# A change to a kernel

A Trainium2 kernel in Tile. Each change is traced through the code before it is run; then its result is given, and at the end why.

## The inputs

From the reference program:

~~~python
D_MODEL = 2048
BATCH = 1
SEQ = 256
DEPTH = 1
CHUNK = 64
Q_BLOCK = 128
N_MEM = 256
SB_HEADS = 8
SB_HEAD_DIM = 128
DSA_HEADS = 8
DSA_HEAD_DIM = 128
IDX_HEADS = 8
IDX_HEAD_DIM = 64
DSA_TOPK_MAX = 256
MEM_HEADS = 4
MEM_HEAD_DIM = 256
N_BRANCH = 3
SB_W = SB_HEADS * SB_HEAD_DIM
DSA_W = DSA_HEADS * DSA_HEAD_DIM
MEM_W = MEM_HEADS * MEM_HEAD_DIM
BRANCH_WIDTH = 1024
IDX_Q_W = IDX_HEADS * IDX_HEAD_DIM
GATE_W = N_BRANCH * D_MODEL
D_IN = 3 * SB_W + 3 * DSA_W + MEM_W + IDX_Q_W + IDX_HEAD_DIM + IDX_HEADS + GATE_W
D_FF = 5504
CONV_WIDTH = 3
ROPE_THETA = 10000.0
NORM_EPS = 1e-6
kernel_name = "hybrid_sb_dsa_mem_convffn_block"
_drawn_inputs = setup_inputs
def setup_inputs(seed: int = 0) -> dict:
    key = jax.random.key(seed)
    ks = jax.random.split(key, 20)
    f32 = jnp.float32
    nrm = lambda k, shape, s: jax.random.normal(k, shape, f32) * s
    gain = lambda k, shape: 1.0 + 0.02 * jax.random.normal(k, shape, f32)
    offset = jax.random.randint(ks[2], (BATCH, 1), 0, 64, dtype=jnp.int32) * CHUNK
    positions = offset + jnp.arange(SEQ, dtype=jnp.int32)[None, :]
    return {
        "x": nrm(ks[0], (BATCH, SEQ, D_MODEL), 1.0),
        "mem": nrm(ks[1], (BATCH, N_MEM, D_MODEL), 1.0),
        "positions": positions,
        "attn_norm": gain(ks[3], (DEPTH, D_MODEL)),
        "mem_norm": gain(ks[4], (DEPTH, D_MODEL)),
        "w_in": nrm(ks[5], (DEPTH, D_MODEL, D_IN), D_MODEL ** -0.5),
        "b_gate": nrm(ks[6], (DEPTH, GATE_W), 0.02),
        "dsa_q_norm": gain(ks[7], (DEPTH, DSA_HEAD_DIM)),
        "dsa_k_norm": gain(ks[8], (DEPTH, DSA_HEAD_DIM)),
        "mem_q_norm": gain(ks[9], (DEPTH, MEM_HEAD_DIM)),
        "mem_k_norm": gain(ks[10], (DEPTH, MEM_HEAD_DIM)),
        "w_mem_kv": nrm(ks[11], (DEPTH, D_MODEL, 2 * MEM_W), D_MODEL ** -0.5),
        "w_branch": nrm(ks[12], (DEPTH, N_BRANCH, BRANCH_WIDTH, D_MODEL), BRANCH_WIDTH ** -0.5),
        "w_out": nrm(ks[13], (DEPTH, D_MODEL, D_MODEL), D_MODEL ** -0.5),
        "ffn_norm": gain(ks[14], (DEPTH, D_MODEL)),
        "w_up": nrm(ks[15], (DEPTH, D_MODEL, 2 * D_FF), D_MODEL ** -0.5),
        "conv_w": nrm(ks[16], (DEPTH, CONV_WIDTH, 2 * D_FF), CONV_WIDTH ** -0.5),
        "conv_b": nrm(ks[17], (DEPTH, 2 * D_FF), 0.02),
        "w_down": nrm(ks[18], (DEPTH, D_FF, D_MODEL), D_FF ** -0.5),
    }
def setup_inputs(seed=0):
    import zlib
    import numpy as np
    out = dict(_drawn_inputs(seed))
    spreads = {}
    factors = {'attn_norm': 3.13,
     'mem_norm': 8.0,
     'b_gate': 8.0,
     'dsa_q_norm': 8.0,
     'dsa_k_norm': 8.0,
     'mem_q_norm': 8.0,
     'mem_k_norm': 8.0,
     'ffn_norm': 3.916,
     'conv_b': 4.083}
    for name, (base, spread) in spreads.items():
        noise = np.random.default_rng([zlib.crc32(name.encode()), seed]).standard_normal(out[name].shape)
        drawn = base * np.exp(spread * noise) if base else spread * noise
        out[name] = __import__('jax').numpy.asarray(drawn.astype(out[name].dtype))
    for name, factor in factors.items():
        out[name] = (out[name] * factor).astype(out[name].dtype)
    return out
~~~

## The kernel

This version passes the check below. Parts that the changes do not touch are left out, as marked.

~~~python
import math
from contextlib import ExitStack
import concourse.bass as bass
import concourse.tile as tile
from concourse import mybir
from concourse.masks import make_identity
from concourse._compat import with_exitstack
F32 = mybir.dt.float32
F32R = mybir.dt.float32r
BF16 = mybir.dt.bfloat16
I32 = mybir.dt.int32
AF = mybir.ActivationFunctionType
ALU = mybir.AluOpType
AX = mybir.AxisListType
P = 128
D = 2048
T = 256
M = 256
KD = D // P
# ... lines 20 to 26 stand in the diff
ATTN_G, MEM_G, FFN_G, B_GATE, CONV_W, CONV_B, MQ_G, MK_G, N_PRM = 0, 16, 32, 48, 96, 354, 440, 442, 444
TWO_PI = 2.0 * math.pi
C1 = 3217.0 / 512.0
C2 = round((TWO_PI - C1) * 2.0 ** 27) / 2.0 ** 27
# ... lines 31 to 41 stand in the diff
    wraw = ctx.enter_context(tc.tile_pool(name="wraw", bufs=4))
# ... lines 43 to 88 stand in the diff
    nc.scalar.dma_start(pos_i, pos)
    inv_sb = const.tile([P, 96], F32, name="inv_sb")
    nc.scalar.dma_start(inv_sb, bcast_rows(inv, 96))
    gqk_sb = const.tile([P, 2, P], F32, name="gqk_sb")
    nc.scalar.dma_start(gqk_sb, bcast_rows(gqk, 2 * P))
    ident = const.tile([P, P], F32, name="ident")
    make_identity(nc, ident)
    ident_bf = const.tile([P, P], BF16, name="ident_bf")
    nc.gpsimd.tensor_copy(ident_bf, ident)
    smask = const.tile([P, P], BF16, name="smask")
    nc.gpsimd.memset(smask, 0.0)
    nc.gpsimd.affine_select(out=smask, in_=smask, compare_op=ALU.is_gt, fill=NEG, base=0,
                            pattern=[[1, P]], channel_multiplier=-1)
    tri_f = const.tile([P, 2, P], F32, name="tri_f")
    nc.gpsimd.memset(tri_f, -1.0)
    nc.gpsimd.affine_select(out=tri_f[:, 0, :], in_=tri_f[:, 0, :], compare_op=ALU.is_ge, fill=0.0, base=0,
                            pattern=[[-1, P]], channel_multiplier=1)
    tri = const.tile([P, 2, P], F32R, name="tri")
    nc.vector.tensor_copy(tri, tri_f)
    def col(i):
        return prm_sb[:, i:i + 1]
    hb = const.tile([P, 48], F32, name="hb")
    nc.vector.tensor_scalar_mul(hb, prm_sb[:, B_GATE:B_GATE + 48], 0.5)
    def rsqrt(pool, v, n):
        y = pool.tile([P, n], F32, name="rs_y")
        t = pool.tile([P, n], F32, name="rs_t")
        nc.vector.tensor_scalar(y.bitcast(I32), v.bitcast(I32), -0.5, 1597463007.0, op0=ALU.mult, op1=ALU.add)
        for _ in range(3):
            nc.vector.scalar_tensor_tensor(t, y, -0.5, v, op0=ALU.mult, op1=ALU.mult)
# ... lines 118 to 134 stand in the diff
        for tt in range(2):
            nc.tensor.transpose(pb[:, tt * P:(tt + 1) * P], r[:, tt:tt + 1].to_broadcast([P, P]), ident)
        o = pool.tile([P, T], F32, name=name)
# ... lines 138 to 164 stand in the diff
        mv = h8("mv").rearrange("p (m c) -> p m c", c=1024)
        def heads256(ps, g0, dst, b0, r=None, r2=None):
            for tt in range(2):
# ... lines 168 to 174 stand in the diff
                    nc.vector.tensor_scalar(v, ss, r2[:, tt:tt + 1], 1.0 / 256, op0=ALU.mult, op1=ALU.mult)
                    nc.vector.tensor_scalar_add(v, v, EPS)
                else:
                    nc.vector.tensor_scalar(v, ss, 1.0 / 256, EPS, op0=ALU.mult, op1=ALU.add)
                y = rsqrt(sp, v, 2)
                if r is not None:
# ... lines 181 to 187 stand in the diff
                    nc.tensor.transpose(pt[:, b * P:(b + 1) * P], nat[:, b * P:(b + 1) * P], ident)
                pv = pt.rearrange("p (h d t) -> p h d t", h=2, d=2)
# ... lines 190 to 215 stand in the diff
        def softmax_tail(e, seg, sums):
            r = sp.tile([P, 2], F32, name="rsum")
            nc.vector.reciprocal(r, sums)
            for tt, (a, b) in enumerate(seg):
                nc.vector.tensor_scalar(e[:, a:b], e[:, a:b], r[:, tt:tt + 1], None, op0=ALU.mult)
# ... lines 221 to 261 stand in the diff
        for tt in range(2):
            nc.vector.tensor_scalar(ang[:, tt * 96:(tt + 1) * 96], inv_sb, posf[:, tt:tt + 1], None, op0=ALU.mult)
        n_ = tp.tile([P, 192], F32, name="n_", bufs=1)
        nh = tp.tile([P, 192], F32, name="nh", bufs=1)
        nl = tp.tile([P, 192], F32, name="nl", bufs=1)
        nc.vector.tensor_scalar(n_, ang, 1.0 / TWO_PI, MAGIC, op0=ALU.mult, op1=ALU.add)
# ... lines 268 to 271 left out
        for c_, m_ in ((C1, nh), (C1, nl), (C2, nh), (C2, nl), (C3, n_)):
            nc.vector.scalar_tensor_tensor(ang, m_, -c_, ang, op0=ALU.mult, op1=ALU.add)
        sh, ch, ab = nh, nl, n_
        nc.scalar.activation(sh, ang, AF.Sin, scale=0.5)
# ... lines 276 to 284 left out
        for i, nm in enumerate(("q", "k")):
            tb = tp.tile([P, 2, 4, 64], F32, name="tab_" + nm, bufs=1)
            for tt in range(2):
                g1, g2 = gqk_sb[:, i, 0:64], gqk_sb[:, i, 64:128]
                nc.vector.tensor_mul(tb[:, tt, 0, :], g1, cs[:, tt, 0:64])
                nc.vector.tensor_mul(tb[:, tt, 1, :], g2, sn[:, tt, 0:64])
                nc.vector.tensor_mul(tb[:, tt, 2, :], g2, cs[:, tt, 0:64])
# ... lines 292 to 298 stand in the diff
            def v(i):
                return tmp[:, i, :w].rearrange("p (h d) -> p h d", d=half)
            x1, x2 = src[:, :, 0:half], src[:, :, half:2 * half]
            nc.vector.tensor_mul(v(0), x1, b(c1))
            nc.vector.tensor_mul(v(1), x2, b(s2))
            nc.vector.tensor_mul(v(2), x2, b(c2))
# ... lines 305 to 332 stand in the diff
            nc.scalar.activation(kz[:, :, tt * P:(tt + 1) * P], pt[:, :256].rearrange("p (z t) -> p z t", t=P), AF.Copy)
        dq = h8("dqT").rearrange("p (h t) -> p h t", t=T)
        dk = h8("dkT").rearrange("p (h t) -> p h t", t=T)
# ... lines 336 to 347 stand in the diff
                    y = rsqrt(sp, v, 4)
# ... lines 349 to 355 stand in the diff
                    for h in range(4):
                        nc.tensor.transpose(pt[:, h * P:(h + 1) * P], nat[:, h * P:(h + 1) * P], ident)
# ... lines 358 to 366 stand in the diff
            sc = tp.tile([P, T], F32, name="sc", bufs=1)
            per = 512 // nk
            for g in range(8 // per):
                pl = pa.tile([P, 512], F32, name="s", bufs=2)
                for j in range(per):
# ... lines 372 to 385 left out
            for r in range(TOPK // 8):
                m8 = sp.tile([P, 8], F32, name="m8")
                nc.vector.max(out=m8, in_=cur[:, :nk])
                nxt = tp.tile([P, T], F32, name="cur")
                nc.vector.match_replace(out=nxt[:, :nk], in_to_replace=m8, in_values=cur[:, :nk], imm_value=-3.4e38)
                cur = nxt
# ... lines 392 to 398 stand in the diff
            mm(pS[:, 0:128], dq[:, h, 0:P], dk[:, h, 0:P], True, True)
            mm(pS[:, 128:384], dq[:, h, P:T], dk[:, h, :], True, True)
            e = tp.tile([P, 512], F32, name="e")[:, :384]
            nc.vector.scalar_tensor_tensor(e, pS[:, :384], P ** -0.5, sel, op0=ALU.mult, op1=ALU.add)
            mx = sp.tile([P, 2], F32, name="mx")
# ... lines 404 to 406 left out
            sums = sp.tile([P, 2], F32, name="sums")
            for tt, (a, b) in enumerate(seg):
                nc.scalar.activation(e[:, a:b], e[:, a:b], AF.Exp, bias=mx[:, tt:tt + 1],
                                     accum_out=sums[:, tt:tt + 1])
            softmax_tail(e, seg, sums)
            pt = pa.tile([P, 512], F32, name="t")
            nc.tensor.transpose(pt[:, 0:128], e[:, 0:128], ident)
            nc.tensor.transpose(pt[:, 128:256], e[:, 128:256], ident)
            nc.tensor.transpose(pt[:, 256:384], e[:, 256:384], ident)
            pT = tp.tile([P, 512], F32, name="pT")
# ... lines 417 to 436 stand in the diff
            mm(pz[:, 256:384], sk[:, h, P:T], sq[:, h, P:T], False, False)
            mm(pz[:, 0:128], ident_bf, smask, False, False)
            mm(pz[:, 256:384], ident_bf, smask, False, True)
            az = tp.tile([P, 512], F32, name="e")[:, :384]
            nc.scalar.activation(az, pz[:, :384], AF.Abs)
# ... lines 442 to 444 left out
            ah = tp.tile([P, 384], F32R, name="ah")
            al = tp.tile([P, 384], F32R, name="al")
            nc.scalar.activation(ah, az, AF.Copy)
            nc.vector.tensor_sub(al, az, ah.bitcast(F32))
            for i, a_ in enumerate((ah, al)):
                mm(pz[:, 0:256], tri[:, 0, :], a_[:, 0:256], False, False)
                mm(pz[:, 128:256], tri[:, 1, :], a_[:, 256:384], False, False)
                mm(pz[:, 256:384], tri[:, 0, :], a_[:, 256:384], False, i == 1)
            pT = tp.tile([P, 512], F32, name="pT")
# ... lines 454 to 501 stand in the diff
                x2.append(xr)
            for q in range(2):
                pt = pa.tile([P, 2, T], F32, name="t")
                for k in range(2):
                    for tt in range(2):
                        nc.tensor.transpose(pt[:, k, tt * P:(tt + 1) * P],
# ... lines 508 to 516 stand in the diff
        r2 = rsqrt(const, v, 2)
        r2b = bcast_cols(const, r2, "r2b")
# ... lines 519 to 539 stand in the diff
                                         bias=col(CONV_B + blk))
                    nc.vector.scalar_tensor_tensor(cv[:, b, :], u[:, b, 1:T + 1], col(CONV_W + 86 + blk), cv[:, b, :],
                                                   op0=ALU.mult, op1=ALU.add)
                    nc.vector.scalar_tensor_tensor(cv[:, b, :], u[:, b, 0:T], col(CONV_W + blk), cv[:, b, :],
                                                   op0=ALU.mult, op1=ALU.add)
                conv.append(cv)
# ... lines 546 to 564 stand in the diff
    import concourse.bacc as bacc
    from concourse.bass_utils import run_bass_kernel_spmd
    c = np.ascontiguousarray
    x, mem, positions = np.asarray(x)[0], np.asarray(mem)[0], np.asarray(positions)[0]
# ... lines 569 to 583 stand in the diff
            for n in _ORDER]
    out = nc.dram_tensor("out_0", (T, D), F32, kind="ExternalOutput").ap()
    with tile.TileContext(nc) as tc:
        hybrid_block(tc, *args, out)
    r = run_bass_kernel_spmd(nc, [{f"in_{n}": a for n, a in arrays.items()}], core_ids=[0])
    return r.results[0]["out_0"].reshape(1, T, D)
~~~

## The check

Each version is built for the chip and then run in the instruction-level simulator with its race detector on. The run must end, and the outputs must be finite and agree with the reference within bounds. A version can fail by a data race, a semaphore race, a deadlock, NaN or inf, wrong values, a read of memory that it has not written, or a refusal by the build. The simulator fills memory that was never written with NaN and refuses most reads of bytes that still belong to an earlier tile. Tile gives a tile its slot at its first write; tiles of one tag take their slots in the order in which the code first writes them, while other ready work may be reordered; a deadlock over slots is found when the kernel is built. The race detector takes semaphore waits and drains, with what follows from them, as order. Queue order serves between TensorE's matmuls and transposes, except in the row-tile case below; on another engine it does not order a compute instruction's write after an earlier compute instruction's read, whatever the distance. It also counts as data races, when nothing orders them, two engines on one PSUM bank and 32-partition quadrant, reads included; two matmuls from different row tiles of one tiling mode into one bank and quadrant; and two Pool instructions in which different Q7 cores both read or both write the same 16 partitions, the cores being counted from each operand's start partition. A wait on an engine's compute instruction covers its earlier compute instructions. Most reads of SBUF or PSUM bytes last written under another tensor's name are refused, padding included.

## Change 1, to the kernel above

~~~diff
--- before.py
+++ after.py
@@ -20,7 +20,6 @@
 DFF = 5504
 NFF = DFF // P
 EPS = 1e-6
-KT = 2
 TOPK = 64
 CHUNK = 64
 QA, KA, VA, QB, KB, VB, QM, QI, GL = 0, 1024, 2048, 3072, 4096, 5120, 6144, 7168, 7752
@@ -31,11 +30,36 @@
 C3 = TWO_PI - C1 - C2
 MAGIC = 12582912.0
 NEG = -1.0e30
+def weight_chunks():
+    for c in range(4):
+        yield "kv", KD, c * 512, 512
+    for base, n in ((QM, 1024), (QI, 512), (QI + 512, 72), (KB, 1024), (QB, 1024), (VB, 1024)):
+        for c in range(0, n, 512):
+            yield "in", KD, base + c, min(512, n - c)
+    for br in (2, 1, 0):
+        for c in range(0, D, 256):
+            yield "in", KD, GL + br * D + c, 256
+            yield "b%d" % br, D // 2 // P, c, 256
+        if br == 2:
+            for base, n in ((KA, 256), (QA, 256), (VA, 512)):
+                for c in range(0, 1024, n):
+                    yield "in", KD, base + c, n
+    for c in range(4):
+        yield "out", KD, c * 512, 512
+    for c in range(0, DFF, 256):
+        for half in range(2):
+            yield "up", KD, half * DFF + c, min(256, DFF - c)
+    for c in range(4):
+        yield "down", NFF, c * 512, 512
+def weight_tiles():
+    for name, nk, c0, n in weight_chunks():
+        kt = min(8, 1024 // n)
+        for j in range(0, nk, kt):
+            yield name, j, min(kt, nk - j), c0, n
 def bcast_rows(ap, n):
     return bass.AP(tensor=ap.tensor, offset=ap.offset, ap=[[0, P], [1, n]])
 @with_exitstack
-def hybrid_block(ctx: ExitStack, tc: tile.TileContext, x, xT, mem, memT, pos, inv, prm, gqk,
-                 w_in, w_mem_kv, w_branch, w_out, w_up, w_down, out):
+def hybrid_block(ctx: ExitStack, tc: tile.TileContext, x, xT, mem, memT, pos, inv, prm, gqk, wts, out):
     nc = tc.nc
     PSUM = bass.MemoryType.PSUM
     const = ctx.enter_context(tc.tile_pool(name="const", bufs=1))
@@ -43,46 +67,51 @@
     whl = ctx.enter_context(tc.tile_pool(name="whl", bufs=3))
     xp = ctx.enter_context(tc.tile_pool(name="xp", bufs=1))
     dram = ctx.enter_context(tc.tile_pool(name="dram", bufs=1, space=bass.MemoryType.DRAM))
-    pj = ctx.enter_context(tc.tile_pool(name="pj", bufs=4, space=PSUM))
+    pj = ctx.enter_context(tc.tile_pool(name="pj", bufs=2, space=PSUM))
     pa = ctx.enter_context(tc.tile_pool(name="pa", bufs=1, space=PSUM))
     def mm(o, l, r, start, stop):
         nc.tensor.matmul(o, l, r, start=start, stop=stop, skip_group_check=True)
-    def raw_tile():
-        return wraw.tile([P, KT, 512], F32, name="raw")
-    def w_tiles(w, nk, c0, n):
-        for j in range(0, nk, KT):
-            kn = min(KT, nk - j)
-            raw = raw_tile()
-            nc.sync.dma_start(raw[:, :kn, :n],
-                              w[j * P:(j + kn) * P, c0:c0 + n].rearrange("(k p) c -> p k c", p=P))
-            hi = whl.tile([P, KT, 512], F32R, name="whi")
-            lo = whl.tile([P, KT, 512], F32R, name="wlo")
+    tiles = enumerate(weight_tiles())
+    def w_tiles(name, nk, c0, n):
+        j = 0
+        while j < nk:
+            at, (name_, j_, kn, c0_, n_) = next(tiles)
+            assert (name_, j_, c0_, n_) == (name, j, c0, n), (name, j, c0, n)
+            raw = wraw.tile([P, 1024], F32, name="raw")
+            nc.sync.dma_start(raw[:, :kn * n], wts[at, :, :kn * n])
+            hi = whl.tile([P, 1024], F32R, name="whi")
+            lo = whl.tile([P, 1024], F32R, name="wlo")
             with tc.high_priority():
-                nc.scalar.activation(hi[:, :kn, :n], raw[:, :kn, :n], AF.Copy)
-                nc.vector.tensor_sub(lo[:, :kn, :n], raw[:, :kn, :n], hi[:, :kn, :n].bitcast(F32))
+                nc.scalar.activation(hi[:, :kn * n], raw[:, :kn * n], AF.Copy)
+                nc.vector.tensor_sub(lo[:, :kn * n], raw[:, :kn * n], hi[:, :kn * n].bitcast(F32))
             for k in range(kn):
-                yield j + k, hi[:, k, :n], lo[:, k, :n]
-    def proj_rows(ah, al, w, nk, c0, n):
-        ps = [pj.tile([P, 512], F32, name="pj") for _ in range(2)]
-        for kt, hi, lo in w_tiles(w, nk, c0, n):
+                yield j + k, hi[:, k * n:(k + 1) * n], lo[:, k * n:(k + 1) * n]
+            j += kn
+    def proj_rows(a, name, nk, c0, n):
+        ps = pj.tile([P, 2, 512], F32, name="pj")
+        for kt, hi, lo in w_tiles(name, nk, c0, n):
             for tt in range(2):
-                lh = ah(kt)[:, tt * P:(tt + 1) * P]
-                ll = al(kt)[:, tt * P:(tt + 1) * P]
-                mm(ps[tt][:, :n], lh, hi, kt == 0, False)
-                mm(ps[tt][:, :n], lh, lo, False, False)
-                mm(ps[tt][:, :n], ll, hi, False, kt == nk - 1)
+                d = ps[:, tt, :n]
+                lh, ll = (a[:, kt, i, tt * P:(tt + 1) * P] for i in range(2))
+                mm(d, lh, hi, kt == 0, False)
+                mm(d, lh, lo, False, False)
+                mm(d, ll, hi, False, kt == nk - 1)
         return ps
-    def proj_cols(ah, al, w, nk, c0, n):
-        nb = n // P
-        ps = [pj.tile([P, 2, T], F32, name="pj") for _ in range((nb + 1) // 2)]
-        for kt, hi, lo in w_tiles(w, nk, c0, n):
-            for b in range(nb):
-                d = ps[b // 2][:, b % 2, :]
+    def proj_cols(a, name, nk, c0, n):
+        ps = pj.tile([P, 2, 2, T], F32, name="pj")
+        for kt, hi, lo in w_tiles(name, nk, c0, n):
+            for b in range(n // P):
                 wh, wl = hi[:, b * P:(b + 1) * P], lo[:, b * P:(b + 1) * P]
-                mm(d, wh, ah(kt), kt == 0 and b % 2 == 0, False)
-                mm(d, wh, al(kt), False, False)
-                mm(d, wl, ah(kt), False, kt == nk - 1)
+                mm(ps[:, b], wh, a[:, kt], kt == 0, False)
+                mm(ps[:, b, 0, :], wl, a[:, kt, 0, :], False, kt == nk - 1)
         return ps
+    def split(dst, src, scale=1.0):
+        nc.scalar.activation(dst[..., 0, :], src, AF.Copy, scale=scale)
+        if isinstance(scale, float) and scale == 1.0:
+            nc.vector.tensor_sub(dst[..., 1, :], src, dst[..., 0, :].bitcast(F32))
+        else:
+            nc.vector.scalar_tensor_tensor(dst[..., 1, :], src, scale, dst[..., 0, :].bitcast(F32),
+                                           op0=ALU.mult, op1=ALU.subtract)
     prm_sb = const.tile([P, N_PRM], F32, name="prm_sb")
     nc.scalar.dma_start(prm_sb, prm)
     pos_i = const.tile([P, 2], I32, name="pos_i")
@@ -118,17 +147,14 @@
             nc.vector.tensor_mul(t, t, y)
             nc.vector.scalar_tensor_tensor(y, t, 1.5, y, op0=ALU.add, op1=ALU.mult)
         return y
-    def row_rstd(pool, src):
-        ss = pool.tile([P, 2, 2], F32, name="ss")
+    def row_rstd(pool, rows, src):
+        ss = pool.tile([P, 2], F32, name="ss")
         for tt in range(2):
-            for h in range(2):
-                nat = raw_tile().rearrange("p k c -> p (k c)")
-                nc.sync.dma_start(nat, src[tt * P:(tt + 1) * P, h * 1024:(h + 1) * 1024])
-                junk = pool.tile([P, 1024], BF16, name="junk")
-                nc.scalar.activation(junk, nat, AF.Square, accum_out=ss[:, tt, h:h + 1])
+            nat = rows.tile([P, D], F32, name="nat_rows", tag="h8")
+            nc.scalar.dma_start(nat, src[tt * P:(tt + 1) * P, :])
+            nc.scalar.activation(nat, nat, AF.Square, accum_out=ss[:, tt:tt + 1])
         v = pool.tile([P, 2], F32, name="msq")
-        nc.vector.tensor_add(v, ss[:, :, 0], ss[:, :, 1])
-        nc.vector.tensor_scalar(v, v, 1.0 / D, EPS, op0=ALU.mult, op1=ALU.add)
+        nc.vector.tensor_scalar(v, ss, 1.0 / D, EPS, op0=ALU.mult, op1=ALU.add)
         return rsqrt(pool, v, 2)
     def bcast_cols(pool, r, name):
         pb = pa.tile([P, 512], F32, name="t")
@@ -138,27 +164,25 @@
         nc.vector.tensor_copy(o, pb[:, :T])
         return o
     x2d = dram.tile([T, D], F32, name="x2d")
-    xh = xp.tile([P, KD, T], F32R, name="xh")
-    xl = xp.tile([P, KD, T], F32R, name="xl")
+    xc = xp.tile([P, KD, 2, T], F32R, name="xc")
     with ExitStack() as actx:
-        hp = actx.enter_context(tc.tile_pool(name="hp", bufs=8))
+        hp = actx.enter_context(tc.tile_pool(name="hp", bufs=6))
+        op = actx.enter_context(tc.tile_pool(name="op", bufs=2))
         sp = actx.enter_context(tc.tile_pool(name="sp", bufs=2))
         t5 = actx.enter_context(tc.tile_pool(name="t5", bufs=2))
+        tg = actx.enter_context(tc.tile_pool(name="tg", bufs=3))
         def h8(name):
             return hp.tile([P, 2048], F32, name=name, tag="h8")
         mctx = ExitStack()
         yp = mctx.enter_context(tc.tile_pool(name="yp", bufs=1))
-        mh = yp.tile([P, KD, M], F32R, name="mh")
-        ml = yp.tile([P, KD, M], F32R, name="ml")
-        for q in range(4):
-            piece = raw_tile().rearrange("p a b -> p (a b)").rearrange("p (k t) -> p k t", t=M)
-            nc.sync.dma_start(piece, memT[4 * q * P:4 * (q + 1) * P, :].rearrange("(k p) t -> p k t", p=P))
-            for k in range(4):
-                kt = 4 * q + k
-                nc.scalar.activation(mh[:, kt, :], piece[:, k, :], AF.Copy, scale=col(MEM_G + kt))
-                nc.vector.scalar_tensor_tensor(ml[:, kt, :], piece[:, k, :], col(MEM_G + kt),
-                                               mh[:, kt, :].bitcast(F32), op0=ALU.mult, op1=ALU.subtract)
-        rmem = row_rstd(yp, mem)
+        mc = yp.tile([P, KD, 2, M], F32R, name="mc")
+        mf = op.tile([P, KD, M], F32, name="mf", tag="oc")
+        pieces = ((0, 1), (1, 4), (4, 8), (8, 12), (12, 16))
+        for a, b in pieces:
+            nc.scalar.dma_start(mf[:, a:b, :], memT[a * P:b * P, :].rearrange("(k p) t -> p k t", p=P))
+        for kt in range(KD):
+            split(mc[:, kt], mf[:, kt, :], col(MEM_G + kt))
+        rmem = row_rstd(yp, hp, mem)
         rmem2 = yp.tile([P, 2], F32, name="rmem2")
         nc.vector.tensor_mul(rmem2, rmem, rmem)
         mkT = h8("mkT").rearrange("p (b t) -> p b t", t=M)
@@ -168,7 +192,7 @@
                 ss = sp.tile([P, 2], F32, name="ss2")
                 junk = t5.tile([P, 512], BF16, name="junk5")
                 for h in range(2):
-                    nc.scalar.activation(junk[:, h * 256:(h + 1) * 256], ps[tt][:, h * 256:(h + 1) * 256], AF.Square,
+                    nc.scalar.activation(junk[:, h * 256:(h + 1) * 256], ps[:, tt, h * 256:(h + 1) * 256], AF.Square,
                                          accum_out=ss[:, h:h + 1])
                 v = sp.tile([P, 2], F32, name="v2")
                 if r is not None:
@@ -181,7 +205,7 @@
                     nc.vector.tensor_scalar(y, y, r[:, tt:tt + 1], None, op0=ALU.mult)
                 nat = t5.tile([P, 512], F32, name="nat")
                 for h in range(2):
-                    nc.vector.tensor_scalar(nat[:, h * 256:(h + 1) * 256], ps[tt][:, h * 256:(h + 1) * 256],
+                    nc.vector.tensor_scalar(nat[:, h * 256:(h + 1) * 256], ps[:, tt, h * 256:(h + 1) * 256],
                                             y[:, h:h + 1], None, op0=ALU.mult)
                 pt = pa.tile([P, 512], F32, name="t")
                 for b in range(4):
@@ -190,26 +214,27 @@
                 for d in range(2):
                     nc.scalar.activation(dst[:, b0 + d:b0 + 4:2, tt * P:(tt + 1) * P], pv[:, :, d, :], AF.Copy,
                                          scale=col(g0 + d))
-        mhf, mlf = (lambda kt: mh[:, kt, :]), (lambda kt: ml[:, kt, :])
+        def normalize_x():
+            rx = row_rstd(yp, hp, x)
+            rxb = bcast_cols(yp, rx, "rxb")
+            xf = op.tile([P, KD, T], F32, name="xf", tag="oc")
+            for a, b in pieces[2:]:
+                a = 0 if a == 4 else a
+                nc.scalar.dma_start(xf[:, a:b, :], xT[a * P:b * P, :].rearrange("(k p) t -> p k t", p=P))
+            for kt in range(KD):
+                nc.vector.scalar_tensor_tensor(xf[:, kt, :], xf[:, kt, :], col(ATTN_G + kt), rxb,
+                                               op0=ALU.mult, op1=ALU.mult)
+            for q in range(4):
+                split(xc[:, 4 * q:4 * q + 4], xf[:, 4 * q:4 * q + 4, :])
         for c in range(2):
-            ps = proj_rows(mhf, mlf, w_mem_kv, KD, c * 512, 512)
+            ps = proj_rows(mc, "kv", KD, c * 512, 512)
+            if c == 0:
+                normalize_x()
             heads256(ps, MK_G, mkT, 4 * c, rmem, rmem2)
         for c in range(2):
-            ps = proj_rows(mhf, mlf, w_mem_kv, KD, 1024 + c * 512, 512)
+            ps = proj_rows(mc, "kv", KD, 1024 + c * 512, 512)
             for mt in range(2):
-                nc.scalar.activation(mv[:, mt, c * 512:(c + 1) * 512], ps[mt], AF.Copy, scale=rmem[:, mt:mt + 1])
-        rx = row_rstd(yp, x)
-        rxb = bcast_cols(yp, rx, "rxb")
-        for q in range(4):
-            piece = raw_tile().rearrange("p a b -> p (a b)").rearrange("p (k t) -> p k t", t=T)
-            nc.sync.dma_start(piece, xT[4 * q * P:4 * (q + 1) * P, :].rearrange("(k p) t -> p k t", p=P))
-            for k in range(4):
-                nc.vector.scalar_tensor_tensor(piece[:, k, :], piece[:, k, :], col(ATTN_G + 4 * q + k), rxb,
-                                               op0=ALU.mult, op1=ALU.mult)
-            s = slice(4 * q, 4 * q + 4)
-            nc.scalar.activation(xh[:, s, :], piece, AF.Copy)
-            nc.vector.tensor_sub(xl[:, s, :], piece, xh[:, s, :].bitcast(F32))
-        xhf, xlf = (lambda kt: xh[:, kt, :]), (lambda kt: xl[:, kt, :])
+                nc.scalar.activation(mv[:, mt, c * 512:(c + 1) * 512], ps[:, mt], AF.Copy, scale=rmem[:, mt:mt + 1])
         mctx.close()
         tctx = ExitStack()
         tp = tctx.enter_context(tc.tile_pool(name="tp", bufs=2))
@@ -221,41 +246,6 @@
         def weighted_values(o, pt, v_of):
             mm(o, v_of(0), pt[:, 0:T], True, False)
             mm(o[:, P:T], v_of(1), pt[:, T:T + P], False, True)
-        mqT = h8("mqT").rearrange("p (b t) -> p b t", t=T)
-        for c in range(2):
-            ps = proj_rows(xhf, xlf, w_in, KD, QM + c * 512, 512)
-            heads256(ps, MQ_G, mqT, 4 * c)
-        om = h8("om").rearrange("p (b t) -> p b t", t=T)
-        seg = ((0, 256), (256, 512))
-        scl = 256 ** -0.5
-        for h in range(4):
-            pS = pa.tile([P, 512], F32, name="s", bufs=2)
-            for tt, (a, b) in enumerate(seg):
-                for d in range(2):
-                    mm(pS[:, a:b], mqT[:, 2 * h + d, tt * P:(tt + 1) * P], mkT[:, 2 * h + d, :],
-                       tt == 0 and d == 0, d == 1)
-            mx = sp.tile([P, 2], F32, name="mx")
-            nc.vector.reduce_max(mx, pS.rearrange("p (a b) -> p a b", b=256), axis=AX.X)
-            nc.vector.tensor_scalar_mul(mx, mx, -scl)
-            e = tp.tile([P, 512], F32, name="e")
-            sums = sp.tile([P, 2], F32, name="sums")
-            for tt, (a, b) in enumerate(seg):
-                nc.scalar.activation(e[:, a:b], pS[:, a:b], AF.Exp, bias=mx[:, tt:tt + 1], scale=scl,
-                                     accum_out=sums[:, tt:tt + 1])
-            softmax_tail(e, seg, sums)
-            pt = pa.tile([P, 512], F32, name="t")
-            for mt in range(2):
-                for tt in range(2):
-                    nc.tensor.transpose(pt[:, mt * 256 + tt * P:mt * 256 + (tt + 1) * P],
-                                        e[:, tt * 256 + mt * P:tt * 256 + (mt + 1) * P], ident)
-            pT = tp.tile([P, 512], F32, name="pT")
-            nc.scalar.activation(pT, pt, AF.Copy)
-            for d in range(2):
-                po = pa.tile([P, T], F32, name="o")
-                for mt in range(2):
-                    mm(po, mv[:, mt, h * 256 + d * P:h * 256 + (d + 1) * P], pT[:, mt * 256:(mt + 1) * 256],
-                       mt == 0, mt == 1)
-                nc.vector.tensor_copy(om[:, 2 * h + d, :], po)
         posf = sp.tile([P, 2], F32, name="posf")
         nc.vector.tensor_copy(posf, pos_i)
         ang = tp.tile([P, 192], F32, name="ang", bufs=1)
@@ -292,7 +282,7 @@
                 nc.vector.tensor_mul(tb[:, tt, 3, :], g1, sn[:, tt, 0:64])
             tabs[nm] = tb
         def rope(dst, src, c1, s2, c2, s1, nh_, half):
-            tmp = tp.tile([P, 4, 256], F32, name="rt")
+            tmp = tp.tile([P, 4, 256], F32, name="rt", bufs=1)
             w = nh_ * half
             def b(t):
                 return t.unsqueeze(1).to_broadcast([P, nh_, half])
@@ -305,28 +295,88 @@
             nc.vector.tensor_mul(v(3), x1, b(s1))
             nc.vector.tensor_sub(dst[:, :, 0:half], v(0), v(1))
             nc.vector.tensor_add(dst[:, :, half:2 * half], v(2), v(3))
+        mqT = h8("mqT").rearrange("p (b t) -> p b t", t=T)
+        for c in range(2):
+            ps = proj_rows(xc, "in", KD, QM + c * 512, 512)
+            heads256(ps, MQ_G, mqT, 4 * c)
+        om = op.tile([P, 8, 2, T], F32R, name="om", tag="oc")
+        seg = ((0, 256), (256, 512))
+        scl = 256 ** -0.5
+        for h in range(4):
+            pS = pa.tile([P, 512], F32, name="s", bufs=2)
+            for tt, (a, b) in enumerate(seg):
+                for d in range(2):
+                    mm(pS[:, a:b], mqT[:, 2 * h + d, tt * P:(tt + 1) * P], mkT[:, 2 * h + d, :],
+                       tt == 0 and d == 0, d == 1)
+            mx = sp.tile([P, 2], F32, name="mx")
+            nc.vector.reduce_max(mx, pS.rearrange("p (a b) -> p a b", b=256), axis=AX.X)
+            nc.vector.tensor_scalar_mul(mx, mx, -scl)
+            e = tp.tile([P, 512], F32, name="e")
+            sums = sp.tile([P, 2], F32, name="sums")
+            for tt, (a, b) in enumerate(seg):
+                nc.scalar.activation(e[:, a:b], pS[:, a:b], AF.Exp, bias=mx[:, tt:tt + 1], scale=scl,
+                                     accum_out=sums[:, tt:tt + 1])
+            softmax_tail(e, seg, sums)
+            pt = pa.tile([P, 512], F32, name="t")
+            for mt in range(2):
+                for tt in range(2):
+                    nc.tensor.transpose(pt[:, mt * 256 + tt * P:mt * 256 + (tt + 1) * P],
+                                        e[:, tt * 256 + mt * P:tt * 256 + (mt + 1) * P], ident)
+            pT = tp.tile([P, 512], F32, name="pT")
+            nc.scalar.activation(pT, pt, AF.Copy)
+            for d in range(2):
+                po = pa.tile([P, T], F32, name="o")
+                for mt in range(2):
+                    mm(po, mv[:, mt, h * 256 + d * P:h * 256 + (d + 1) * P], pT[:, mt * 256:(mt + 1) * 256],
+                       mt == 0, mt == 1)
+                split(om[:, 2 * h + d], po)
+        acc = []
+        def merge(br, o, then=None):
+            first = not acc
+            if first:
+                acc.extend(h8("acc").rearrange("p (b t) -> p b t", t=T) for _ in range(2))
+            for c in range(8):
+                pg = proj_cols(xc, "in", KD, GL + br * D + c * 256, 256)
+                th = tg.tile([P, 2, T], F32, name="th")
+                nc.scalar.activation(th, pg[:, :, 1, :], AF.Copy)
+                nc.vector.tensor_add(th, pg[:, :, 0, :], th)
+                for b in range(2):
+                    i = br * 16 + c * 2 + b
+                    nc.scalar.activation(th[:, b, :], th[:, b, :], AF.Tanh, scale=0.5, bias=hb[:, i:i + 1])
+                pb = proj_cols(o, "b%d" % br, 8, c * 256, 256)
+                a_ = acc[c // 4][:, (c % 4) * 2:(c % 4) * 2 + 2, :]
+                t_ = tg.tile([P, 2, T], F32, name="pbr", bufs=2)
+                nc.scalar.activation(t_, pb[:, :, 1, :], AF.Copy)
+                nc.vector.tensor_add(t_, pb[:, :, 0, :], t_)
+                if first:
+                    nc.vector.scalar_tensor_tensor(a_, th, 1.0, t_, op0=ALU.add, op1=ALU.mult)
+                    continue
+                nc.vector.scalar_tensor_tensor(t_, th, 1.0, t_, op0=ALU.add, op1=ALU.mult)
+                nc.vector.tensor_add(a_, a_, t_)
+                if then is not None:
+                    then(slice(2 * c, 2 * c + 2), a_)
         qiT = hp.tile([P, 2048], F32, name="qiT", tag="h8").rearrange("p (b t) -> p b t", t=512)[:, :, :T]
         kz = tp.tile([P, 2, T], F32, name="kz", bufs=1)
         wsc = tp.tile([P, 2, 8], F32, name="wsc", bufs=1)
-        ps = proj_rows(xhf, xlf, w_in, KD, QI, 512)
+        ps = proj_rows(xc, "in", KD, QI, 512)
         for tt in range(2):
             c_, s_ = cs[:, tt, 64:96], sn[:, tt, 64:96]
             nat = t5.tile([P, 512], F32, name="nat")
-            rope(nat.rearrange("p (h d) -> p h d", d=64), ps[tt].rearrange("p (h d) -> p h d", d=64),
+            rope(nat.rearrange("p (h d) -> p h d", d=64), ps[:, tt].rearrange("p (h d) -> p h d", d=64),
                  c_, s_, c_, s_, 8, 32)
             pt = pa.tile([P, 512], F32, name="t")
             for b in range(4):
                 nc.tensor.transpose(pt[:, b * P:(b + 1) * P], nat[:, b * P:(b + 1) * P], ident)
             nc.scalar.activation(qiT[:, :, tt * P:(tt + 1) * P], pt.rearrange("p (b t) -> p b t", t=P), AF.Copy)
-        ps = proj_rows(xhf, xlf, w_in, KD, QI + 512, 72)
+        ps = proj_rows(xc, "in", KD, QI + 512, 72)
         for tt in range(2):
             c_, s_ = cs[:, tt, 64:96], sn[:, tt, 64:96]
             nat = t5.tile([P, 512], F32, name="nat")
             kn = nat[:, :256].rearrange("p (z d) -> p z d", d=P)
             nc.vector.memset(nat[:, :256], 0.0)
-            rope(kn[:, 0:1, 0:64], ps[tt][:, 0:64].unsqueeze(1), c_, s_, c_, s_, 1, 32)
+            rope(kn[:, 0:1, 0:64], ps[:, tt, 0:64].unsqueeze(1), c_, s_, c_, s_, 1, 32)
             nc.vector.tensor_copy(kn[:, 1, 64:128], kn[:, 0, 0:64])
-            nc.vector.tensor_scalar_mul(wsc[:, tt, :], ps[tt][:, 64:72], 8.0 ** -0.5 * 64.0 ** -0.5)
+            nc.vector.tensor_scalar_mul(wsc[:, tt, :], ps[:, tt, 64:72], 8.0 ** -0.5 * 64.0 ** -0.5)
             pt = pa.tile([P, 512], F32, name="t")
             for z in range(2):
                 nc.tensor.transpose(pt[:, z * P:(z + 1) * P], kn[:, z, :], ident)
@@ -336,12 +386,12 @@
         dv = h8("dv").rearrange("p (m c) -> p m c", c=1024)
         for nm, base, dst in (("k", KB, dk), ("q", QB, dq)):
             for c in range(2):
-                ps = proj_rows(xhf, xlf, w_in, KD, base + c * 512, 512)
+                ps = proj_rows(xc, "in", KD, base + c * 512, 512)
                 for tt in range(2):
                     ss = sp.tile([P, 4], F32, name="ss4")
                     junk = t5.tile([P, 512], BF16, name="junk5")
                     for h in range(4):
-                        nc.scalar.activation(junk[:, h * P:(h + 1) * P], ps[tt][:, h * P:(h + 1) * P], AF.Square,
+                        nc.scalar.activation(junk[:, h * P:(h + 1) * P], ps[:, tt, h * P:(h + 1) * P], AF.Square,
                                              accum_out=ss[:, h:h + 1])
                     v = sp.tile([P, 4], F32, name="v4")
                     nc.vector.tensor_scalar(v, ss, 1.0 / P, EPS, op0=ALU.mult, op1=ALU.add)
@@ -349,7 +399,7 @@
                     nat = t5.tile([P, 512], F32, name="nat")
                     nv = nat.rearrange("p (h d) -> p h d", d=P)
                     tb = tabs[nm]
-                    rope(nv, ps[tt].rearrange("p (h d) -> p h d", d=P),
+                    rope(nv, ps[:, tt].rearrange("p (h d) -> p h d", d=P),
                          tb[:, tt, 0, :], tb[:, tt, 1, :], tb[:, tt, 2, :], tb[:, tt, 3, :], 4, 64)
                     nc.vector.tensor_mul(nv, nv, y.unsqueeze(2).to_broadcast([P, 4, P]))
                     pt = pa.tile([P, 512], F32, name="t")
@@ -358,9 +408,9 @@
                     nc.scalar.activation(dst[:, 4 * c:4 * c + 4, tt * P:(tt + 1) * P],
                                          pt.rearrange("p (h t) -> p h t", t=P), AF.Copy)
         for c in range(2):
-            ps = proj_rows(xhf, xlf, w_in, KD, VB + c * 512, 512)
+            ps = proj_rows(xc, "in", KD, VB + c * 512, 512)
             for mt in range(2):
-                nc.scalar.activation(dv[:, mt, c * 512:(c + 1) * 512], ps[mt], AF.Copy)
+                nc.scalar.activation(dv[:, mt, c * 512:(c + 1) * 512], ps[:, mt], AF.Copy)
         sel = tp.tile([P, 384], F32, name="sel", bufs=1)
         for tt in range(2):
             nk = P * (tt + 1)
@@ -392,7 +442,7 @@
             s_ = sel[:, 0:128] if tt == 0 else sel[:, 128:384]
             nc.vector.tensor_tensor(s_, cur[:, :nk], sc[:, :nk], op=ALU.is_equal)
             nc.vector.tensor_scalar_mul(s_, s_, NEG)
-        od = h8("od").rearrange("p (h t) -> p h t", t=T)
+        od = op.tile([P, 8, 2, T], F32R, name="od", tag="oc")
         seg = ((0, 128), (128, 384))
         for h in range(8):
             pS = pa.tile([P, 512], F32, name="s", bufs=2)
@@ -417,20 +467,22 @@
             nc.scalar.activation(pT[:, :384], pt[:, :384], AF.Copy)
             po = pa.tile([P, T], F32, name="o")
             weighted_values(po, pT, lambda s: dv[:, s, h * P:(h + 1) * P])
-            nc.vector.tensor_copy(od[:, h, :], po)
+            split(od[:, h], po)
+        merge(2, om)
         sq = h8("sqT").rearrange("p (h t) -> p h t", t=T)
         sk = h8("skT").rearrange("p (h t) -> p h t", t=T)
         sv = h8("sv").rearrange("p (m c) -> p m c", c=1024)
         for base, dst, scl in ((KA, sk, 1.0), (QA, sq, P ** -0.5)):
-            for c in range(2):
-                ps = proj_cols(xhf, xlf, w_in, KD, base + c * 512, 512)
-                for b in range(2):
-                    nc.scalar.activation(dst[:, 4 * c + 2 * b:4 * c + 2 * b + 2, :], ps[b], AF.Copy, scale=scl)
+            for c in range(4):
+                ps = proj_cols(xc, "in", KD, base + c * 256, 256)
+                d = dst[:, 2 * c:2 * c + 2, :]
+                nc.scalar.activation(d, ps[:, :, 1, :], AF.Copy, scale=scl)
+                nc.vector.scalar_tensor_tensor(d, ps[:, :, 0, :], scl, d, op0=ALU.mult, op1=ALU.add)
         for c in range(2):
-            ps = proj_rows(xhf, xlf, w_in, KD, VA + c * 512, 512)
+            ps = proj_rows(xc, "in", KD, VA + c * 512, 512)
             for mt in range(2):
-                nc.scalar.activation(sv[:, mt, c * 512:(c + 1) * 512], ps[mt], AF.Copy)
-        osb = h8("osb").rearrange("p (h t) -> p h t", t=T)
+                nc.scalar.activation(sv[:, mt, c * 512:(c + 1) * 512], ps[:, mt], AF.Copy)
+        osb = op.tile([P, 8, 2, T], F32R, name="osb", tag="oc")
         for h in range(8):
             pz = pa.tile([P, 512], F32, name="s", bufs=2)
             mm(pz[:, 0:256], sk[:, h, 0:P], sq[:, h, :], True, False)
@@ -454,48 +506,21 @@
             nc.scalar.activation(pT[:, :384], pz[:, :384], AF.Exp)
             po = pa.tile([P, T], F32, name="o")
             weighted_values(po, pT, lambda s: sv[:, s, h * P:(h + 1) * P])
-            nc.vector.tensor_copy(osb[:, h, :], po)
-        acc = [h8("acc").rearrange("p (b t) -> p b t", t=T) for _ in range(2)]
+            split(osb[:, h], po)
+        merge(1, od)
         tctx.close()
         gp = actx.enter_context(tc.tile_pool(name="gp", bufs=1))
-        tp = actx.enter_context(tc.tile_pool(name="tg", bufs=2))
-        gh = gp.tile([P, KD, T], F32R, name="gh")
-        gl = gp.tile([P, KD, T], F32R, name="gl")
-        for i, (br, o) in enumerate(((2, om), (1, od), (0, osb))):
-            oh = hp.tile([P, 8, T], F32R, name="oh", tag="h8")
-            ol = hp.tile([P, 8, T], F32R, name="ol", tag="h8")
-            nc.scalar.activation(oh, o, AF.Copy)
-            nc.vector.tensor_sub(ol, o, oh.bitcast(F32))
-            for c in range(4):
-                pg = proj_cols(xhf, xlf, w_in, KD, GL + br * D + c * 512, 512)
-                th = tp.tile([P, 4, T], F32, name="th")
-                for b in range(4):
-                    nc.scalar.activation(th[:, b, :], pg[b // 2][:, b % 2, :], AF.Tanh, scale=0.5,
-                                         bias=hb[:, br * 16 + c * 4 + b:br * 16 + c * 4 + b + 1])
-                pb = proj_cols(lambda kt: oh[:, kt, :], lambda kt: ol[:, kt, :], w_branch[br], 8, c * 512, 512)
-                for q in range(2):
-                    a_ = acc[c // 2][:, (c % 2) * 4 + 2 * q:(c % 2) * 4 + 2 * q + 2, :]
-                    t_ = th[:, 2 * q:2 * q + 2, :]
-                    if i == 0:
-                        nc.vector.scalar_tensor_tensor(a_, t_, 1.0, pb[q], op0=ALU.add, op1=ALU.mult)
-                        continue
-                    nc.vector.scalar_tensor_tensor(t_, t_, 1.0, pb[q], op0=ALU.add, op1=ALU.mult)
-                    nc.vector.tensor_add(a_, a_, t_)
-                    if i == 2:
-                        s = slice(4 * c + 2 * q, 4 * c + 2 * q + 2)
-                        nc.scalar.activation(gh[:, s, :], a_, AF.Copy, scale=0.5)
-                        nc.vector.scalar_tensor_tensor(gl[:, s, :], a_, 0.5, gh[:, s, :].bitcast(F32),
-                                                       op0=ALU.mult, op1=ALU.subtract)
-        x2h = xp.tile([P, KD, T], F32R, name="x2h", tag="xh")
-        x2l = xp.tile([P, KD, T], F32R, name="x2l", tag="xl")
+        mg = gp.tile([P, KD, 2, T], F32R, name="mg")
+        merge(0, osb, lambda blocks, a_: split(mg[:, blocks], a_, 0.5))
+        x2c = xp.tile([P, KD, 2, T], F32R, name="x2c", tag="xc")
         ss = const.tile([P, 2, 4], F32, name="ssx2")
         for c in range(4):
-            ps = proj_rows(lambda kt: gh[:, kt, :], lambda kt: gl[:, kt, :], w_out, KD, c * 512, 512)
+            ps = proj_rows(mg, "out", KD, c * 512, 512)
             x2 = []
             for tt in range(2):
-                xr = tp.tile([P, 512], F32, name="xr", bufs=4)
+                xr = gp.tile([P, 512], F32, name="xr", bufs=4)
                 nc.sync.dma_start(xr, x[tt * P:(tt + 1) * P, c * 512:(c + 1) * 512])
-                nc.vector.tensor_add(xr, xr, ps[tt])
+                nc.vector.tensor_add(xr, xr, ps[:, tt])
                 nc.sync.dma_start(x2d[tt * P:(tt + 1) * P, c * 512:(c + 1) * 512], xr)
                 junk = t5.tile([P, 512], BF16, name="junk5")
                 nc.scalar.activation(junk, xr, AF.Square, accum_out=ss[:, tt, c:c + 1])
@@ -508,9 +533,7 @@
                                             x2[tt][:, (2 * q + k) * P:(2 * q + k + 1) * P], ident)
                 for k in range(2):
                     kt = 4 * c + 2 * q + k
-                    nc.scalar.activation(x2h[:, kt, :], pt[:, k, :], AF.Copy, scale=col(FFN_G + kt))
-                    nc.vector.scalar_tensor_tensor(x2l[:, kt, :], pt[:, k, :], col(FFN_G + kt),
-                                                   x2h[:, kt, :].bitcast(F32), op0=ALU.mult, op1=ALU.subtract)
+                    split(x2c[:, kt], pt[:, k, :], col(FFN_G + kt))
         v = const.tile([P, 2], F32, name="vx2")
         nc.vector.reduce_sum(v, ss, axis=AX.X)
         nc.vector.tensor_scalar(v, v, 1.0 / D, EPS, op0=ALU.mult, op1=ALU.add)
@@ -519,21 +542,19 @@
     with ExitStack() as fctx:
         ap_ = fctx.enter_context(tc.tile_pool(name="ap", bufs=1))
         up = fctx.enter_context(tc.tile_pool(name="up", bufs=2))
-        fh = ap_.tile([P, NFF, T], F32R, name="fh")
-        fl = ap_.tile([P, NFF, T], F32R, name="fl")
-        x2hf, x2lf = (lambda kt: x2h[:, kt, :]), (lambda kt: x2l[:, kt, :])
-        for c0 in range(0, NFF, 4):
-            nb = min(4, NFF - c0)
+        fc = ap_.tile([P, NFF, 2, T], F32R, name="fc")
+        for c0 in range(0, NFF, 2):
+            nb = min(2, NFF - c0)
             conv = []
             for half in range(2):
-                ps = proj_cols(x2hf, x2lf, w_up, KD, half * DFF + c0 * P, nb * P)
-                u = up.tile([P, 4, T + 2], F32, name="u")
+                ps = proj_cols(x2c, "up", KD, half * DFF + c0 * P, nb * P)
+                u = up.tile([P, 2, T + 2], F32, name="u", bufs=3)
                 nc.gpsimd.memset(u[:, :, 0:2], 0.0)
-                for q in range((nb + 1) // 2):
-                    n = min(2, nb - 2 * q)
-                    nc.vector.tensor_mul(u[:, 2 * q:2 * q + n, 2:], ps[q][:, :n, :],
-                                         r2b.unsqueeze(1).to_broadcast([P, n, T]))
-                cv = up.tile([P, 4, T], F32, name="cv%d" % half)
+                uv = u[:, :nb, 2:]
+                nc.scalar.activation(uv, ps[:, :nb, 1, :], AF.Copy)
+                nc.vector.tensor_add(uv, ps[:, :nb, 0, :], uv)
+                nc.vector.tensor_mul(uv, uv, r2b.unsqueeze(1).to_broadcast([P, nb, T]))
+                cv = up.tile([P, 2, T], F32, name="cv%d" % half)
                 for b in range(nb):
                     blk = half * NFF + c0 + b
                     nc.scalar.activation(cv[:, b, :], u[:, b, 2:], AF.Identity, scale=col(CONV_W + 172 + blk),
@@ -546,19 +567,15 @@
             g_, v_ = conv[0][:, :nb, :], conv[1][:, :nb, :]
             nc.scalar.activation(g_, g_, AF.Silu)
             nc.vector.tensor_mul(v_, g_, v_)
-            s = slice(c0, c0 + nb)
-            nc.scalar.activation(fh[:, s, :], v_, AF.Copy)
-            nc.vector.tensor_sub(fl[:, s, :], v_, fh[:, s, :].bitcast(F32))
+            split(fc[:, c0:c0 + nb], v_)
         for c in range(4):
-            ps = proj_rows(lambda kt: fh[:, kt, :], lambda kt: fl[:, kt, :], w_down, NFF, c * 512, 512)
+            ps = proj_rows(fc, "down", NFF, c * 512, 512)
             for tt in range(2):
                 xr = up.tile([P, 512], F32, name="xr2")
                 nc.sync.dma_start(xr, x2d[tt * P:(tt + 1) * P, c * 512:(c + 1) * 512])
-                o = up.tile([P, 512], F32, name="o")
-                nc.vector.tensor_add(o, xr, ps[tt])
-                nc.sync.dma_start(out[tt * P:(tt + 1) * P, c * 512:(c + 1) * 512], o)
-_ORDER = ["x", "xT", "mem", "memT", "pos", "inv", "prm", "gqk", "w_in", "w_mem_kv", "w_branch", "w_out", "w_up",
-          "w_down"]
+                nc.vector.tensor_add(xr, xr, ps[:, tt])
+                nc.sync.dma_start(out[tt * P:(tt + 1) * P, c * 512:(c + 1) * 512], xr)
+_ORDER = ["x", "xT", "mem", "memT", "pos", "inv", "prm", "gqk", "wts"]
 def kernel(x, mem, positions, attn_norm, mem_norm, w_in, b_gate, dsa_q_norm, dsa_k_norm, mem_q_norm, mem_k_norm,
            w_mem_kv, w_branch, w_out, ffn_norm, w_up, conv_w, conv_b, w_down):
     import numpy as np
@@ -569,15 +586,22 @@
     rows = [attn_norm, mem_norm, ffn_norm, b_gate, conv_w, conv_b, mem_q_norm, mem_k_norm]
     prm = np.concatenate([np.asarray(a).reshape(-1, P) for a in rows], axis=0)
     half = lambda n: (10000.0 ** (-np.arange(n) / n)).astype(np.float32)
+    w_branch = np.asarray(w_branch)[0]
+    mats = {"in": np.asarray(w_in)[0], "kv": np.asarray(w_mem_kv)[0], "out": np.asarray(w_out)[0],
+            "up": np.asarray(w_up)[0], "down": np.asarray(w_down)[0], "b0": w_branch[0], "b1": w_branch[1],
+            "b2": w_branch[2]}
+    plan = list(weight_tiles())
+    wts = np.zeros((len(plan), P, 1024), mats["in"].dtype)
+    for at, (name, j, kn, c0, n) in enumerate(plan):
+        block = mats[name][j * P:(j + kn) * P, c0:c0 + n].reshape(kn, P, n)
+        wts[at, :, :kn * n] = block.transpose(1, 0, 2).reshape(P, kn * n)
     arrays = {
         "x": c(x), "xT": c(x.T), "mem": c(mem), "memT": c(mem.T),
         "pos": c(positions.reshape(2, P).T),
         "inv": c(np.concatenate([half(64), half(32)]).reshape(1, 96)),
         "prm": c(prm.T),
         "gqk": c(np.concatenate([np.asarray(dsa_q_norm), np.asarray(dsa_k_norm)], axis=0).reshape(1, 2 * P)),
-        "w_in": c(np.asarray(w_in)[0]), "w_mem_kv": c(np.asarray(w_mem_kv)[0]),
-        "w_branch": c(np.asarray(w_branch)[0]), "w_out": c(np.asarray(w_out)[0]),
-        "w_up": c(np.asarray(w_up)[0]), "w_down": c(np.asarray(w_down)[0]),
+        "wts": wts,
     }
     nc = bacc.Bacc("TRN2", target_bir_lowering=False, num_devices=1)
     args = [nc.dram_tensor(f"in_{n}", arrays[n].shape, mybir.dt.from_np(arrays[n].dtype), kind="ExternalInput").ap()
~~~

### Trace

1. Hunks in diff order.
 - `KT` goes; `weight_chunks`/`weight_tiles` give a global weight plan.
 - The signature takes `wts`.
 - `pj` goes from 4 one-bank buffers to 2 buffers of `[P, 2, 512]` or `[P, 2, 2, T]`.
 - `w_tiles`, `proj_rows` and `proj_cols` are rewritten, and `split` is new.
 - `row_rstd` loads whole rows into tag `h8`.
 - `xh`/`xl` become `xc`; `hp` goes from 8 to 6 buffers; `op` (2, tag `oc`) and `tg` (3) are new.
 - `mc` and `mf` replace `mh`/`ml`.
 - `normalize_x` moves between the first kv projection and its `heads256`.
 - The memory attention moves after `rope`, and `rt` takes one buffer.
 - `merge` runs per branch; `om`, `od` and `osb` become split tiles in `oc`.
 - `mg` and `xr` sit in `gp`; `x2c` reuses tag `xc`.
 - The FFN works two blocks at a time with `fc`.
 - The host packs `wts`.

2. Does consumption follow the plan?
 - kv: four chunks at 0, 512, 1024 and 1536, matching `c * 512` and `1024 + c * 512`.
 - Then QM twice, QI, QI+512 (72 wide), KB, QB, VB. The code calls them in that order.
 - `merge(2, om)` alternates gate and `b2`, 256 wide. KA and QA follow in four 256s each, VA in two 512s, then branches 1 and 0, out, up, down.
 - Last up: c0 = 42, nb = 1, n = 128, `DFF - 5376` = 128.
 - Tile heights: n = 72 gives kt = 8 and 576 columns; n = 128 gives 8 and 1024; down has 21 pairs and one single.
 - The host block `(kn, P, n)` transposed to `P, kn * n` agrees with `hi[:, k * n:(k + 1) * n]`. This closes.

3. Does `proj_cols` accumulate correctly? `ps[:, b]` is 2 × 256 fp32, exactly one 2 KiB bank. At kt = 0, `mm(ps[:, b], wh, a[:, kt], kt == 0, False)` clears and writes bank b; then `mm(ps[:, b, 0, :], wl, ...)` adds. At kt = 7 and kt = 15 nothing is cleared. Half 0 holds wh·ah + wl·ah and half 1 holds wh·al. The readers add them as `nc.vector.tensor_add(th, pg[:, :, 0, :], th)`, with one PSUM input. `proj_rows` puts each tt in its own bank. PSUM use is 2 × 2 for `pj` plus `s` 2, `t` 1 and `o` 1, which is 8 banks.

4. Is `split` legal? ScalarE writes part 0 and VectorE reads it with `src`. When `src` is PSUM (`po`, `pt`), the read of part 0 makes VectorE follow ScalarE within one `split`, so these two reads do not share the bank. A scale of 0.5 takes the mult/subtract path. No fault here.

5. Does moving `normalize_x` upset slots? `rsqrt(pool, v, 2)` makes `y = pool.tile(..., name="rs_y")`; both `rmem` and `rx` come from `yp`, `bufs=1`. They share one slot, so `rx` waits for the last read of `rmem`: `scale=rmem[:, mt:mt + 1]` on the fourth kv chunk. Formerly `rx` came after that read.
 - Chunk 3's read of `rmem` writes `mv`, tag `h8`, and the code first writes `mkT`, of the same tag, before `mv`.
 - `mkT` is first written in chunk 0's `heads256`, which reads its `pt`.
 - That `pt` has tag `t`, one slot.
 - `bcast_cols` took its `pb` of tag `t` earlier in code order, so it must be written first, and its transposes read `rx`.
 - The loop closes: `rx` → `rmem` → chunk 3 → `mv` → `mkT` → `pt` → `pb` → `rx`. Reordering other work does not break it, because each link is a slot, a same-tag order or a data read. This is a real slot deadlock if the build gets that far.

6. Does SBUF hold the pools? The Trainium skill's SBUF page gives 224 KiB less 16 KiB of descriptor scratch, about 208 KiB = 212,992 B per partition.
 - `const`: 1792 + 32 + 384 + 1024 + 512 + 256 + 256 + 1024 + 1024 + 192, plus 4 × 32 and `r2b` 1024 = 7,648.
 - `wraw` 4 × 4096 = 16,384; `whl` 6 × 4096 = 24,576; `xp` 32,768. Running total 81,376.
 - `hp` 6 × 8192 = 49,152; `op` 2 × 16,384 = 32,768. Total 163,296.
 - `sp`: eleven visible tags × 2 × 32 = 704. `t5`: 2 × (1024 + 2048) = 6,144. `tg`: 3 × 2048 + 2 × 2048 = 10,240. Total 180,384.

7. What stands on top of 180,384?
 - With `yp`: `mc` 32,768, `rxb` 1,024 and five small tiles of 32 give 33,952. Sum 214,336, which is 1,344 over.
 - With `gp`: `mg` 16 × 2 × 256 × 4 = 32,768 and `xr` 4 × 2048 = 8,192 give 40,960. Sum 221,344, which is 8,352 over.
 - With `tp`, visible tiles alone are near 32 KiB; lines left out can only add, so the exact total is not formed.
 - Test against the earlier kernel: 81,376 + 65,536 + 704 + 6,144 + 32,768 (`gh`, `gl`) + `th` 8,192 + `xr` 8,192 = 202,912, inside the limit. The method does not contradict the passing code.
 - The growth is `op` (+32,768) and `tg` kept open, against only 16,384 saved in `hp`.

8. Could a pool be gone by then? `hp`, `op`, `sp`, `t5` and `tg` are all entered on `actx`, and `gp` is too; only `tctx` closes before it. During `merge(0, osb, ...)` the tiles `osb`, `acc`, `th`, `pbr` and `mg` are all in use, so their pools are live. The sum stands.

9. The rest, briefly. FFN: 81,376 + `fc` 88,064 + about 18.5 KB fits. `h8` with six slots: `mkT`, `mv`, `mqT`, `qiT`, `dk`, `dq` fill it, and `dv` waits for the memory attention, which needs none of the later tiles. `uv` is written before `cv` reads it, and the memset covers columns 0 and 1. `x2c` waits for the last gate's reads of `xc`.

10. Weighing. Two faults lie in the build: the pools total more than the partition holds, already with `yp` and by 8 KiB with `gp`; and the one-slot `rs_y` closes a cycle. Laying out the pools comes before scheduling reaches the cycle, since `yp` must be placed before its tiles get slots. The forecast is a refusal for space, with the slot deadlock the near alternative should slots be placed lazily or the limit be wider.

Verdict before the run: the build refuses it (chance of passing: 4 in 100).

### Result

The version was refused by the build.

~~~text
ValueError: Not enough space for pool "yp" with 33.15625 kb per partition, max_allocated=0 in MemoryType.SB. There was 31.6875 kb per partition left
  Pool allocated at kernel.py:177
  line 611, in kernel: hybrid_block(tc, *args, out)
~~~

## Trying a fix

Steps 6 and 7 found this fault. The message gives `yp` 33.15625 kb, the 33,952 B of step 7, against 31.6875 kb (32,448 B) left, 1,504 B short. Step 7's `gp`, 40,960 B, would be refused next, and step 5's `rs_y` cycle stands behind both.

~~~diff
--- before.py
+++ after.py
@@ -64,5 +64,5 @@
     PSUM = bass.MemoryType.PSUM
     const = ctx.enter_context(tc.tile_pool(name="const", bufs=1))
-    wraw = ctx.enter_context(tc.tile_pool(name="wraw", bufs=4))
+    wraw = ctx.enter_context(tc.tile_pool(name="wraw", bufs=3))
     whl = ctx.enter_context(tc.tile_pool(name="whl", bufs=3))
     xp = ctx.enter_context(tc.tile_pool(name="xp", bufs=1))
@@ -167,9 +167,9 @@
     xc = xp.tile([P, KD, 2, T], F32R, name="xc")
     with ExitStack() as actx:
-        hp = actx.enter_context(tc.tile_pool(name="hp", bufs=6))
+        hp = actx.enter_context(tc.tile_pool(name="hp", bufs=5))
         op = actx.enter_context(tc.tile_pool(name="op", bufs=2))
         sp = actx.enter_context(tc.tile_pool(name="sp", bufs=2))
         t5 = actx.enter_context(tc.tile_pool(name="t5", bufs=2))
-        tg = actx.enter_context(tc.tile_pool(name="tg", bufs=3))
+        tg = actx.enter_context(tc.tile_pool(name="tg", bufs=2))
         def h8(name):
             return hp.tile([P, 2048], F32, name=name, tag="h8")
@@ -216,5 +216,5 @@
                                          scale=col(g0 + d))
         def normalize_x():
-            rx = row_rstd(yp, hp, x)
+            rx = row_rstd(sp, hp, x)
             rxb = bcast_cols(yp, rx, "rxb")
             xf = op.tile([P, KD, T], F32, name="xf", tag="oc")
@@ -346,5 +346,5 @@
                 pb = proj_cols(o, "b%d" % br, 8, c * 256, 256)
                 a_ = acc[c // 4][:, (c % 4) * 2:(c % 4) * 2 + 2, :]
-                t_ = tg.tile([P, 2, T], F32, name="pbr", bufs=2)
+                t_ = tg.tile([P, 2, T], F32, name="pbr", bufs=1)
                 nc.scalar.activation(t_, pb[:, :, 1, :], AF.Copy)
                 nc.vector.tensor_add(t_, pb[:, :, 0, :], t_)
~~~

The cuts free 8,192 B in `hp`, 4,096 in `wraw` and 4,096 in `tg`; `sp` gains 128. That leaves 48,704 B, enough for `yp` and `gp`. At most five `h8` tiles live together: `acc` twice, `sk`, `sq`, `sv`. With `rx` in `sp`, `rmem` keeps its slot and the cycle opens. The main risk is `tp`: its printed tiles take 32,320 B, and left-out lines likely add several KiB. A later hidden fault is possible. Chance of passing: 77 in 100.

The patched version passed the check.

The pass confirms that the pools, `tp` with its left-out lines included, now fit; the patched version was not run on a chip. The patch cures the shortage, giving up one buffer each of `raw`, `h8`, `th` and `pbr`. No run tested the `rx` hunk alone. "would be refused next" is not shown: `tp` is placed before `gp`, and its printed 32,320 B leave 128 of 32,448. The `tp` forecast guessed at left-out lines.

## Why change 1 failed

Pools open at one time share a partition, as the message shows; the sizes come from the code. Before the change there was no `op`, and the pool named "tg" opened only after `mctx` and `tctx` had closed. The second rule, from Tile's slots: a one-buffer tag cannot take its next tile before the last read of the tile it holds. Formerly `rx` came after `rmem`'s last read. No run showed that fault.

On a chip. The build refuses this version, so no program exists and nothing reaches a chip.

The trace in hindsight. Steps 6 and 7 decided it: the 33,952 B for `yp` is exact. False in step 7: "1,344 over"; the message gives 1,504. "8,352 over" is likewise 8,512 against the 32,448 B left. The 160 B gap lies in step 6's limit or in tags on left-out lines; the print does not say which. Step 1 calls `tg` "new"; a pool of that name with two buffers stood later in the old code. Step 7's `tp` figure counts visible tiles alone and stands as a lower bound; the patched version leaves `tp` unchanged, so it fits in 48,704 B. Step 8's "only `tctx` closes before it" is false: `mctx` closes earlier too; the `gp` sum does not count `yp`, so that step's conclusion stands.

Step 5's cycle through one-slot `rs_y` follows from the code but was not run, the build stopping earlier. The patched version lacks it, since `rx` comes from `sp`, two buffers. The result settles that space is refused first.

To carry over. When a change adds or enlarges a pool, opens one earlier or keeps one open longer, sum in bytes every pool open at each later pool's opening. When a helper takes its result from a one-buffer pool, check whether a second call moved earlier must wait for the first result's last read.
